# A change to a kernel

A Trainium2 kernel in Tile. Each change is traced through the code before it is run; then its result is given, and at the end why.

## The inputs

From the reference program:

~~~python
D_MODEL = 1024
BATCH = 1
SEQ = 512
DEPTH = 2
MLA_HEADS = 4
MLA_Q_LORA = 384
MLA_KV_LORA = 256
MLA_NOPE_DIM = 128
MLA_ROPE_DIM = 64
MLA_V_DIM = 128
MLA_WIDTH = MLA_HEADS * MLA_V_DIM
ROPE_THETA = 10000.0
Q_BLOCK = 128
MLSTM_HEADS = 4
MLSTM_HEAD_DIM = 64
MLSTM_WIDTH = MLSTM_HEADS * MLSTM_HEAD_DIM
MLSTM_CONV = 5
MLSTM_CHUNK = 64
FNET_GROUPS = 4
FNET_GROUP_DIM = 64
FNET_WIDTH = FNET_GROUPS * FNET_GROUP_DIM
MIX_WIDTH = MLA_WIDTH + MLSTM_WIDTH + FNET_WIDTH
IN_SPLITS = (MLA_Q_LORA, MLA_KV_LORA, MLA_ROPE_DIM, MLSTM_WIDTH, MLSTM_WIDTH, MLSTM_WIDTH, 4 * MLSTM_HEADS, FNET_WIDTH)
D_IN = MLA_Q_LORA + MLA_KV_LORA + MLA_ROPE_DIM + 3 * MLSTM_WIDTH + 4 * MLSTM_HEADS + FNET_WIDTH
D_FF = 2816
PLE_DIM = 256
EPS = 1e-6
kernel_name = 'hybrid_mla_mlstm_fnet_macaron_encoder'
~~~

The reference program's inputs, by name, type and shape:

~~~text
x: float32 [1, 512, 1024]
p: float32 [2, 1, 512, 256]
positions: int32 [1, 512]
ffn1_norm: float32 [2, 1024]
ffn1_w_gate: float32 [2, 1024, 2816]
ffn1_w_up: float32 [2, 1024, 2816]
ffn1_w_down: float32 [2, 2816, 1024]
mix_norm: float32 [2, 1024]
w_in: float32 [2, 1024, 1744]
mla_q_norm: float32 [2, 384]
mla_w_uq: float32 [2, 384, 768]
mla_kv_norm: float32 [2, 256]
mla_w_ukv: float32 [2, 256, 1024]
mlstm_conv_w: float32 [2, 5, 256]
mlstm_conv_b: float32 [2, 256]
mlstm_w_q: float32 [2, 4, 64, 64]
mlstm_w_k: float32 [2, 4, 64, 64]
mlstm_i_bias: float32 [2, 2, 4]
mlstm_f_bias: float32 [2, 2, 4]
mlstm_head_norm: float32 [2, 256]
mlstm_skip: float32 [2, 256]
fnet_w: float32 [2, 4, 64, 64]
fnet_b: float32 [2, 256]
w_out: float32 [2, 1024, 1024]
ffn2_norm: float32 [2, 1024]
ffn2_w_gate: float32 [2, 1024, 2816]
ffn2_w_up: float32 [2, 1024, 2816]
ffn2_w_down: float32 [2, 2816, 1024]
ple_gate_norm: float32 [2, 1024]
ple_w_gate: float32 [2, 1024, 1024]
ple_w_proj: float32 [2, 256, 1024]
ple_post_norm: float32 [2, 1024]
final_norm: float32 [1024]
~~~

## The kernel

This version passes the check below. Parts that the changes do not touch are left out, as marked.

~~~python
import math
from contextlib import ExitStack
import numpy as np
import concourse.bass as bass
import concourse.tile as tile
from concourse import mybir
from concourse._compat import with_exitstack
F32 = mybir.dt.float32
F32R = mybir.dt.float32r
I32 = mybir.dt.int32
AF = mybir.ActivationFunctionType
ALU = mybir.AluOpType
AX = mybir.AxisListType
P = 128
L = 2
D = 1024
T = 512
NT = T // P
NK = D // P
DFF = 2816
NF = DFF // P
QL = 384
KVL = 256
NH = 4
PLE = 256
EPS = 1e-6
HALF = T // 2
LEAD = 5
H = T // 2
PLAIN = 3
PLAIN0 = 4
GROUPS = (5, 4, 4, 4, 5)
NA = max(GROUPS) + 1
QD = 6
NB = HALF + 2
CHUNK = 8 * P
MLA_SCALE = (128 + 64) ** -0.5
_G = {}
_off = 0
for _n, _w in (("ffn1", 8), ("mix", 8), ("ffn2", 8), ("pleg", 8), ("post", 8), ("qn", 3), ("kvn", 2),
               ("cw", 10), ("cb", 2), ("hn", 2), ("skip", 2), ("fb", 2), ("ifb", 16)):
    _G[_n] = (_off, _w)
    _off += _w
GW = _off
NG = L * GW + 8
C_ID = 0
C_ID2 = C_ID + P
C_DFT = C_ID2 + 64
C_INV = C_DFT + 2 * P
C_SGN = C_INV + 1
C_N = C_SGN + 1
TWO_PI = 2.0 * math.pi
_c1 = math.floor(TWO_PI * 2 ** 9) / 2 ** 9
_c2 = math.floor((TWO_PI - _c1) * 2 ** 21) / 2 ** 21
_c3 = TWO_PI - _c1 - _c2
CH = {}
_n = 0
def _chunks(name, count):
    global _n
    CH[name] = _n
    _n += count
_chunks("slab", 4)
_chunks("f1gu", 2 * NF)
_chunks("f1d", NF)
_chunks("inN", 3)
_chunks("inT", 10)
_chunks("inF", 2)
_chunks("small", 1)
_chunks("ukvv", 1)
_chunks("uqr", 2)
_chunks("ukq", NH)
_chunks("out", 8)
_chunks("f2gu", 2 * NF)
_chunks("f2d", NF)
_chunks("proj", 2)
_chunks("gate", 8)
NCH = _n
@with_exitstack
def trunk(ctx: ExitStack, tc, xT, pT, pos, W, gains, cst, dftc, out):
    nc = tc.nc
    pools = lambda name, bufs, **kw: ctx.enter_context(tc.tile_pool(name=name, bufs=bufs, **kw))
    cp = pools("cp", 1)
    hp = pools("hp", 1)
    xp = pools("xp", 1)
    wp = pools("wp", 3)
    sp = pools("sp", 2)
    ps = pools("ps", 4, space=bass.MemoryType.PSUM)
    def bank(tag="ps"):
        return ps.tile([P, T], F32, tag=tag, name=tag)
    mm = nc.tensor.matmul
    V, S, G = nc.vector, nc.scalar, nc.gpsimd
    gv = cp.tile([P, NG], F32, name="gv")
    nc.scalar.dma_start(gv, gains)
    cs = cp.tile([P, C_N], F32, name="cs")
    nc.gpsimd.dma_start(cs, cst)
    ident = cs[:, C_ID:C_ID + P]
    ones = cp.tile([P, 1], F32, name="ones")
    V.memset(ones, 1.0)
    ident2 = cp.tile([P, 64], F32R, name="ident2")
    def late_constants():
        S.copy(ident2, cs[:, C_ID2:C_ID2 + 64])
    def gcol(l, name, i=0):
        o, _ = _G[name]
        c = l * GW + o + i
        return gv[:, c:c + 1]
    def lo_of(lo, x, hi):
        V.tensor_tensor(lo, x, hi.bitcast(F32), op=ALU.subtract)
    def split(hi, lo, x):
        S.copy(hi, x)
        lo_of(lo, x, hi)
    def stream(l, c, width=CHUNK):
        raw = wp.tile([P, width], F32, tag="wraw", name="wraw", bufs=2)
        nc.sync.dma_start(raw, W[l, c, :, 0:width])
        hi = wp.tile([P, width], F32R, tag="whi", name="whi")
        lo = wp.tile([P, width], F32R, tag="wlo", name="wlo")
        split(hi, lo, raw)
        return hi, lo
    def mm3(o, wh, wl, xh, xl, first, last):
        mm(o, wh, xh, start=first, stop=False)
        mm(o, wh, xl, start=False, stop=False)
        mm(o, wl, xh, start=False, stop=last)
    def rsqrt(y, v, n):
        s = sp.tile([P, n], I32, tag="rs_i", name="rs_i")
        V.tensor_single_scalar(s, v.bitcast(I32), 1, op=ALU.arith_shift_right)
        g = sp.tile([P, n], I32, tag="rs_g", name="rs_g")
        V.tensor_scalar(g, s, -1.0, 1597463007.0, op0=ALU.mult, op1=ALU.add)
        g = g.bitcast(F32)
        for i in range(3):
            a = sp.tile([P, n], F32, tag="rs_a", name="rs_a")
            V.scalar_tensor_tensor(a, g, -0.5, g, op0=ALU.mult, op1=ALU.mult)
            V.tensor_tensor(a, a, v, op=ALU.mult)
            t = y if i == 2 else sp.tile([P, n], F32, tag="rs_y", name="rs_y")
            V.scalar_tensor_tensor(t, a, 1.5, g, op0=ALU.add, op1=ALU.mult)
            g = t
    class Norm:
        def __init__(self, n):
            self.n, self.acc, self.sqs = n, None, []
        def square(self, x):
            if self.acc is None:
                self.acc = sp.tile([P, T], F32, tag="sqacc", name="sqacc")
                S.activation(self.acc, x, AF.Square)
                self.sqs.append(None)
            else:
                sq = sp.tile([P, T], F32, tag="sq", name="sq", bufs=1)
                S.activation(sq, x, AF.Square)
                self.sqs.append(sq)
        def sum(self):
            sq = self.sqs.pop(0)
            if sq is not None:
                V.tensor_tensor(self.acc, self.acc, sq, op=ALU.add)
        def add(self, x):
            self.square(x)
            self.sum()
        def tok(self, by=None, pt=None):
            pt = bank("pm") if pt is None else pt
            for c in range(NT):
                mm(pt[:, c:c + 1], self.acc[:, c * P:(c + 1) * P], ones, start=True, stop=True)
            var = sp.tile([P, NT], F32, tag="var", name="var")
            r = sp.tile([P, NT], F32, tag="rtok", name="rtok", bufs=4)
            if by is None:
                V.tensor_scalar(var, pt[:, 0:NT], 1.0 / self.n, EPS, op0=ALU.mult, op1=ALU.add)
            else:
# ... lines 163 to 165 left out
            rsqrt(r, var, NT)
            if by is not None:
                V.tensor_tensor(r, r, by, op=ALU.mult)
            return r
        def bc(self, r, scale=1.0, pb=None):
            pb = bank("pm") if pb is None else pb
            for c in range(NT):
                nc.tensor.transpose(pb[:, c * P:(c + 1) * P], r[:, c:c + 1].to_broadcast([P, P]), ident)
            rb = sp.tile([P, T], F32, tag="rbc", name="rbc", bufs=3)
            S.activation(rb, pb, AF.Copy, scale=scale)
            return rb
    cosT = cp.tile([P, T], F32, name="cosT")
    sinT = cp.tile([P, T], F32, name="sinT")
    def rope_tables():
        def tile(tag, dt=F32, bufs=None):
            return sp.tile([P, T], dt, tag=tag, name="rope", bufs=bufs)
        pi = tile("sq", I32, 1)
        nc.scalar.dma_start(pi, pos)
        r = tile("rbc", bufs=3)
        V.tensor_copy(r, pi)
        V.tensor_scalar(r, r, cs[:, C_INV:C_INV + 1], None, op0=ALU.mult)
        k = tile("rbc", bufs=3)
        V.tensor_scalar(k, r, 1.0 / TWO_PI, None, op0=ALU.mult)
        big = 1.5 * 2.0 ** 23
        V.tensor_scalar(k, k, big, None, op0=ALU.add)
        V.tensor_scalar(k, k, -big, None, op0=ALU.add)
        k1 = tile("sqacc")
        big1 = 1.5 * 2.0 ** 34
        V.tensor_scalar(k1, k, big1, None, op0=ALU.add)
        V.tensor_scalar(k1, k1, -big1, None, op0=ALU.add)
        k0 = tile("sqacc")
        V.tensor_tensor(k0, k, k1, op=ALU.subtract)
        for m, cc in ((k1, _c1), (k0, _c1), (k1, _c2), (k0, _c2), (k, _c3)):
            V.scalar_tensor_tensor(r, m, -cc, r, op0=ALU.mult, op1=ALU.add)
        V.tensor_scalar(r, r, math.pi, -math.pi, op0=ALU.min, op1=ALU.max)
        yield
        sn = tile("sq", bufs=1)
        S.activation(sn, r, AF.Sin)
        S.activation(r, r, AF.Sin, scale=0.5)
        yield
        V.tensor_scalar(sinT, sn, cs[:, C_SGN:C_SGN + 1], None, op0=ALU.mult)
        V.tensor_tensor(r, r, r, op=ALU.mult)
        V.tensor_scalar(cosT, r, -2.0, 1.0, op0=ALU.mult, op1=ALU.add)
        yield
    h = hp.tile([P, NK, T], F32, name="h")
    class Stage:
        def __init__(self, g):
            self.g, self.norm = g, Norm(D)
            self.hi, self.lo = [None] * NK, [None] * NK
        def chunk(self, m, norm=True):
            self.high(m, norm)
            self.low(m, norm)
        def high(self, m, norm=True):
            xh = xp.tile([P, T], F32R, tag="xh", name="xh", bufs=NK)
            S.activation(xh, h[:, m], AF.Copy, scale=self.g(m))
            self.hi[m] = xh
            if norm:
                self.norm.square(h[:, m])
        def low(self, m, norm=True):
            xl = xp.tile([P, T], F32R, tag="xl", name="xl", bufs=NK)
            V.scalar_tensor_tensor(xl, h[:, m], self.g(m), self.hi[m].bitcast(F32), op0=ALU.mult, op1=ALU.subtract)
            self.lo[m] = xl
            if norm:
                self.norm.sum()
        def tok(self):
            self.rt = self.norm.tok()
        def bc(self):
            self.rb = self.norm.bc(self.rt)
    def blocks(o, hi, lo, st, base=0, ks=range(NK)):
        for k in ks:
            b = slice((base + k) * P, (base + k + 1) * P)
            mm3(o, hi[:, b], lo[:, b], st.hi[k], st.lo[k], k == 0, k == NK - 1)
    def ffn(l, cgu, cd, st, nxt, first=False, late=False):
        with tc.tile_pool(name="ap", bufs=1) as ap, tc.manual_schedule():
            items, clock = [], [0.0]
            def item(us, run, tasks=()):
                items.append((clock[0], run, tasks))
                clock[0] += us
            def tile(tag, bufs, shape, dt=F32):
                return ap.tile([P] + shape, dt, tag=tag, name=tag, bufs=bufs)
            def qd(name="qd", dt=F32):
                return tile("qd", QD, [T], dt)
            def qa():
                return tile("qa", 4, [T])
            def pw():
                return tile("pw", 6, [2, T], F32R)
            LAST = NF - GROUPS[-1]
            acts = {}
            def act(f):
                if f not in acts:
                    acts[f] = tile("ah", NA, [T], F32R), tile("al", NA, [T], F32R)
                return acts[f]
            class Chunk:
                def __init__(self, c):
                    self.c, self.raw, self.hi, self.lo = c, None, None, None
                def load(self):
                    if self.raw is None:
                        self.raw = wp.tile([P, CHUNK], F32, tag="wraw", name="wraw", bufs=2)
                        nc.sync.dma_start(self.raw, W[l, self.c])
                def high(self, n=1):
                    if self.hi is None:
                        self.load()
                        self.hi = wp.tile([P, CHUNK], F32R, tag="whi", name="whi")
                        for i in range(n):
                            b = slice(i * CHUNK // n, (i + 1) * CHUNK // n)
                            S.copy(self.hi[:, b], self.raw[:, b])
                def low(self):
                    if self.lo is None:
                        self.high()
                        self.lo = wp.tile([P, CHUNK], F32R, tag="wlo", name="wlo")
                        lo_of(self.lo, self.raw, self.hi)
                def tasks(self, n=1, lead=12.0):
                    def prep():
                        self.high(n)
                        self.low()
                    return [(lead + 6.0, self.load), (lead, prep)]
            np0 = PLAIN0 if first else PLAIN
            Th, Tl = [], []
            xgs, ts, side = {}, {}, []
            def step():
                for x in list(side):
                    if next(x, None) is None:
                        side.remove(x)
            def gated(f):
                ps2 = pairs[f]
                t = qa()
                V.tensor_tensor(t, ps2[0], st.rb, op=ALU.mult)
                S.activation(t, t, AF.Silu)
                yield True
                V.tensor_tensor(t, ps2[1], t, op=ALU.mult)
                ah, al = act(f)
                S.copy(ah, t)
                yield True
                lo_of(al, t, ah)
            def quarters(i):
                xg = xgs[i] = tile("pw", 6, [2, T])
                for j in range(2):
                    S.activation(xg[:, j], h[:, i + 4 * j], AF.Copy, scale=st.g(i + 4 * j))
                t = ts[i] = tile("pw", 6, [4, H])
                b11, b12, b22 = xg[:, 0, 0:H], xg[:, 0, H:T], xg[:, 1, H:T]
                G.tensor_tensor(t[:, 0], b11, b12, op=ALU.subtract)
                G.tensor_tensor(t[:, 1], b22, b12, op=ALU.subtract)
            def combined(i):
                xg, t = xgs.pop(i), ts[i]
                V.scalar_tensor_tensor(t[:, 2], t[:, 0], -1.0, xg[:, 1, H:T], op0=ALU.mult, op1=ALU.subtract)
                V.scalar_tensor_tensor(t[:, 3], t[:, 2], -1.0, xg[:, 1, 0:H], op0=ALU.mult, op1=ALU.subtract)
            def combined_high(i):
                Th.append(tile("th", 4, [4, H], F32R))
                S.copy(Th[i], ts[i])
            def combined_low(i):
                Tl.append(tile("tl", 4, [4, H], F32R))
                lo_of(Tl[i], ts.pop(i), Th[i])
            def gate(f):
                side.append(gated(f))
                next(side[-1])
            pairs = []
            chunks = [Chunk(cgu + n) for n in range(2 * np0)]
            norm_bank = []
            def tok():
                norm_bank.append(bank("pm"))
                st.rt = st.norm.tok(pt=norm_bank[0])
            def bc():
                st.rb = st.norm.bc(st.rt, pb=norm_bank[0])
            def plain(n, ks=range(NK)):
                if n % 2 == 0 and 0 in ks:
                    pairs.append((bank("ps"), bank("pm")))
                blocks(pairs[n // 2][n % 2], chunks[n].hi, chunks[n].lo, st, ks=ks)
            def beside(n):
                if n + 2 < 2 * np0:
                    chunks[n + 2].high()
                if n + 1 < 2 * np0:
                    chunks[n + 1].low()
            def slabs():
                pairs.extend([(bank("ps"), bank("pm")) for _ in range(2)])
                raws, his, los = [], [], []
                half = lambda x, k: x[k // 2][:, k % 2 * T:(k % 2 + 1) * T]
                def load(k):
                    if k % 2 == 0:
                        raws.append(wp.tile([P, CHUNK], F32, tag="wraw", name="wraw", bufs=2))
                    nc.sync.dma_start(half(raws, k), W[l, CH["slab"] + k // 2, :, k % 2 * T:(k % 2 + 1) * T])
                for m in range(3):
                    nc.scalar.dma_start(h[:, m], xT[:, m])
                for k in range(4):
                    load(k)
                    if k:
                        nc.sync.dma_start(h[:, k + 2], xT[:, k + 2])
                for m in range(6, NK):
                    nc.sync.dma_start(h[:, m], xT[:, m])
                for k in range(NK):
                    if k in (2, 4):
                        load(k + 2)
                        load(k + 3)
                    if k % 2 == 0:
                        his.append(wp.tile([P, CHUNK], F32R, tag="whi", name="whi"))
                        los.append(wp.tile([P, CHUNK], F32R, tag="wlo", name="wlo"))
                    st.high(k, norm=False)
                    S.copy(half(his, k), half(raws, k))
                    st.low(k, norm=False)
                    lo_of(half(los, k), half(raws, k), half(his, k))
                    st.norm.square(h[:, k])
                    st.norm.sum()
                    if k >= 6:
                        combined_high(k - 6)
                    if k >= 4:
                        quarters(k - 4)
                    if k >= 6:
                        combined_low(k - 6)
                    if k >= 5:
                        combined(k - 5)
                    for i in range(4):
                        b = slice(i * P, (i + 1) * P)
                        mm3(pairs[i // 2][i % 2], half(his, k)[:, b], half(los, k)[:, b], st.hi[k], st.lo[k],
                            k == 0, k == NK - 1)
                    if k == 6:
                        chunks[4].high()
                chunks[4].low()
                chunks[5].high()
                tok()
            def opening(n):
                def run():
                    plain(n)
                    beside(n)
                    if n == 4:
                        combined(3)
                    if n < 6:
                        combined_high(n - 2)
                    step()
                    for f in {5: (0, 1), 6: (2,), 7: (3,)}.get(n, ()):
                        gate(f)
                    if n < 6:
                        combined_low(n - 2)
                    if n == 4:
                        bc()
                return run
            def opening2():
                for ks in (range(NK - 1), range(NK - 1, NK)):
                    plain(0, ks)
                    plain(1, ks)
                chunks[2].high()
                chunks[2].low()
                quarters(0)
                quarters(1)
                for i in range(2):
                    combined(i)
                    combined_high(i)
                for i in range(2):
                    combined_low(i)
                tok()
                chunks[3].high()
            def later(n):
                def run():
                    plain(n)
                    beside(n)
                    if n == 2:
                        quarters(2)
                        quarters(3)
                    if n in (2, 3):
                        combined(n)
                        combined_high(n)
                    step()
                    if late and n == 5:
                        step()
                    for f in (range(n - 3, n - 2), {4: (0, 1), 5: (2,)}.get(n, ()))[late]:
                        if f >= 0:
                            gate(f)
                    if n in (2, 3):
                        combined_low(n)
                    if n == 2 + late:
                        bc()
                return run
            loads = lambda n: [(18.0, chunks[n].load)]
            if first:
                item(22.4, slabs)
                for n in range(4, 2 * np0):
                    item(5.6, opening(n), loads(n))
            else:
                def prepare():
                    for n in range(2):
                        chunks[n].high()
                        chunks[n].low()
                item(11.2, opening2, [(19.0, lambda: (chunks[0].load(), chunks[1].load())), (18.0, prepare)])
                for n in range(2, 2 * np0):
                    item(5.6, later(n), loads(n))
            U = {}
            def parts(u, src):
                p = U[u]["w", src] = pw()
                S.copy(p[:, 0], U[u][src])
                lo_of(p[:, 1], U[u][src], p[:, 0])
            def load(u, name, half, add=None):
                up = W[l, cgu + 2 * u + 1]
                gate = W[l, cgu + 2 * u]
                def dma():
                    U[u][name] = qd()
                    nc.sync.dma_start(U[u][name], up[:, half * T:(half + 1) * T])
                def acc():
                    nc.gpsimd.dma_start(U[u][name], up[:, T:2 * T] if add == "A22" else gate[:, 0:T],
                                        accum_op=ALU.add)
                return [(24.0, dma), (17.0, acc)] if add else [(17.0, dma)]
            def sums(u):
                d = U[u]
                raw = d["gate"].raw
                d["S2"] = qa()
                V.tensor_tensor(d["S2"], raw[:, 0:T], d["S1"], op=ALU.add)
                d["S4"] = qa()
                V.tensor_tensor(d["S4"], raw[:, T:2 * T], d["S2"], op=ALU.add)
            def right(name):
                if name in ("B11", "B21", "B22"):
                    k0, c = {"B11": (0, 0), "B21": (4, 0), "B22": (4, H)}[name]
                    return [(st.hi[k0 + i][:, c:c + H], st.lo[k0 + i][:, c:c + H]) for i in range(4)]
                j = ("T1", "T3", "T2", "T4").index(name)
                return [(Th[i][:, j], Tl[i][:, j]) for i in range(4)]
            def product(u, o, wh, wl, name, first):
                for i, (bh, bl) in enumerate(right(name)):
                    b = slice(i * P, (i + 1) * P)
                    for j, (x, y) in enumerate(((wh, bh), (wh, bl), (wl, bh))):
                        mm(U[u][o], x[:, b], y, start=first and i + j == 0, stop=i == 3 and j == 2,
                           skip_group_check=not first)
            def small(tag):
                return tile(tag, 2, [H])
            h1, h2 = slice(0, H), slice(H, T)
            def finish(u):
                d = U[u]
                S.activation(d["g2"], d["g2"], AF.Silu)
                G.tensor_tensor(d["g2"], d["g2"], d["c22"], op=ALU.mult)
            def finish2(u):
                d = U.pop(u)
                ah, al = act(u)
                split(ah[:, h2], al[:, h2], d["g2"])
            def p1(u):
                U[u] = {"gate": Chunk(cgu + 2 * u)}
                def run():
                    d = U[u]
                    d["B"] = bank("ps")[:, 0:H]
                    hi, lo = d["gate"].hi, d["gate"].lo
                    product(u, "B", hi[:, 0:T], lo[:, 0:T], "B11", True)
                    d["g1"] = small("g1")
                    S.copy(d["g1"], d["B"])
                    step()
                return run, U[u]["gate"].tasks(2, 10.1)
            def p5(u):
                def run():
                    d = U[u]
                    d["E"] = bank("ps")[:, 0:H]
                    p = d["w", "S1"]
                    product(u, "E", p[:, 0], p[:, 1], "T1", True)
                    step()
                def prep():
                    parts(u, "S1")
                    sums(u)
                return run, load(u, "S1", 0, "A22") + [(7.0, prep)]
            def p2(u, after=None):
                def run():
                    d = U[u]
                    d["A"] = bank("pm")[:, 0:H]
                    hi, lo = d["gate"].hi, d["gate"].lo
                    product(u, "A", hi[:, T:2 * T], lo[:, T:2 * T], "B21", True)
                    V.tensor_tensor(d["g1"], d["g1"], d["A"], op=ALU.add)
                    G.tensor_tensor(d["g1"], d["g1"], st.rb[:, h1], op=ALU.mult)
                    step()
                    if after is not None:
                        finish2(after)
                return run, []
            def p6(u):
                def run():
                    d = U[u]
                    p = d["w", "S2"]
                    product(u, "B", p[:, 0], p[:, 1], "T2", False)
                    d["g2"] = small("g2")
                    S.copy(d["g2"], d["B"])
                return run, [(7.0, lambda: parts(u, "S2"))]
            def p7(u, after=None):
                def run():
                    d = U[u]
                    p = d["w", "S3"]
                    product(u, "B", p[:, 0], p[:, 1], "T3", False)
                    d["c22"] = small("c22")
                    S.copy(d["c22"], d["B"])
                    V.scalar_tensor_tensor(d["c22"], d["E"], -1.0, d["c22"], op0=ALU.mult, op1=ALU.subtract)
                    S.activation(d["g1"], d["g1"], AF.Silu)
                    if u >= LAST:
                        G.tensor_tensor(d["g1"], d["g1"], st.rb[:, h1], op=ALU.mult)
                        G.tensor_tensor(d["c22"], d["c22"], st.rb[:, h2], op=ALU.mult)
                    if after is not None:
                        finish(after)
                return run, load(u, "S3", 0, "A11") + [(7.0, lambda: parts(u, "S3"))]
            def p4(u):
                def run():
                    d = U[u]
                    p = d["w", "A22"]
                    product(u, "B", p[:, 0], p[:, 1], "T4", False)
                    V.scalar_tensor_tensor(d["g1"], d["B"], -1.0, d["g1"], op0=ALU.mult, op1=ALU.mult)
                    ah, al = act(u)
                    split(ah[:, h1], al[:, h1], d["g1"])
                return run, load(u, "A22", 1) + [(7.0, lambda: parts(u, "A22"))]
            def p3(u):
                def run():
                    d = U[u]
                    p = d["w", "S4"]
                    product(u, "E", p[:, 0], p[:, 1], "B22", False)
                    V.tensor_tensor(d["g2"], d["g2"], d["E"], op=ALU.add)
                    G.tensor_tensor(d["g2"], d["g2"], st.rb[:, h2], op=ALU.mult)
                return run, [(7.0, lambda: parts(u, "S4"))]
            pys = {}
            def flush(m, last):
                y = pys.pop(m)
                if not last:
                    py, y = y, qa()
                    V.tensor_tensor(y, py, st.rb, op=ALU.mult)
                V.scalar_tensor_tensor(h[:, m], y, 0.5, h[:, m], op0=ALU.mult, op1=ALU.add)
                if last:
                    nxt.high(m)
                    if m:
                        nxt.low(m - 1)
                    if m == NK - 1:
                        nxt.low(m)
            def down(f0, nf, pieces, last):
                ws = {}
                for m, a, b in pieces:
                    tasks, new = [], []
                    for j in range((m * nf + a) // 8, (m * nf + b - 1) // 8 + 1):
                        if j not in ws:
                            ws[j] = Chunk(cd + f0 + j)
                            tasks += ws[j].tasks(lead=8.0)
                    def run(m=m, a=a, b=b):
                        if a == 0:
                            pys[m] = bank("pm" if m % 2 or last and m < 4 else "ps")
                        for i in range(a, b):
                            w = ws[(m * nf + i) // 8]
                            c = slice((m * nf + i) % 8 * P, ((m * nf + i) % 8 + 1) * P)
                            mm3(pys[m], w.hi[:, c], w.lo[:, c], *acts[f0 + i], i == 0, i == nf - 1)
                        if b == nf:
                            flush(m, last)
                    yield 0.7 * (b - a), run, tasks
            def put(us, rt):
                item(us, *rt)
            SL = 1.434
            put(SL, p1(np0))
            put(SL, p5(np0))
            put(SL, p2(np0))
            g, f0 = 0, 0
            for u in range(np0, NF - 1):
                prev = u - 1 if u > np0 else None
                put(SL, p6(u))
                put(SL, p1(u + 1))
                put(SL, p7(u, prev))
                put(SL, p5(u + 1))
                put(SL, p4(u))
                put(SL, p2(u + 1, prev))
                put(SL, p3(u))
                if u == f0 + GROUPS[g]:
                    rope = rope_tables() if first and g == 0 else None
                    for m, x in enumerate(down(f0, GROUPS[g], [(m, 0, GROUPS[g]) for m in range(NK)], False)):
                        item(*x)
                        if rope and m in (0, 4, 6):
                            if m == 0:
                                item(0.0, late_constants)
                            item(0.0, lambda rope=rope: next(rope))
                    f0 += GROUPS[g]
                    g += 1
            u, n = NF - 1, GROUPS[g]
            order = [(0, 0, 2), (1, 0, 2), (0, 2, n - 1), (1, 2, n - 1), (2, 0, n - 1),
                     (0, n - 1, n), (1, n - 1, n), (2, n - 1, n), (3, 0, n)]
            ds = list(down(f0, n, order + [(m, 0, n) for m in range(4, NK)], True))
            put(SL, p6(u))
            item(*ds[0])
            put(SL, p7(u, u - 1))
# ... lines 632 to 640 left out
            for t0, run, _ in items:
                while tasks and tasks[0][0] <= t0:
                    tasks.pop(0)[2]()
                run()
    def mix(l, st, nxt):
        with tc.tile_pool(name="mp", bufs=1) as mp, tc.manual_schedule(engines={mybir.EngineType.PE}):
            SLOTS = {"t2": 5, "tm": 3, "w1": 6, "sx": 4, "cx": 4, "m": 8, "hs": 2, "lat": 10}
            def t2(name, tag="t2", dt=F32):
                return mp.tile([P, T], dt, tag=tag, name=name, bufs=SLOTS[tag])
            def pair(name, tag):
                return t2(name + "h", tag, F32R), t2(name + "l", tag, F32R)
            def xpair():
                return (xp.tile([P, T], F32R, tag="xh", name="xh", bufs=NK),
                        xp.tile([P, T], F32R, tag="xl", name="xl", bufs=NK))
            def inT(i, tag="ps"):
                wh, wl = stream(l, CH["inT"] + i)
                pt = bank(tag)
                blocks(pt, wh, wl, st)
                return pt
            ys = [None] * NK
            def tokens(first, n, width, after=()):
                per = -(-NK // n)
                pns = [bank() for _ in range(NT)]
                for k in range(NK):
                    if k % per == 0:
                        wh, wl = stream(l, first + k // per, width * min(per, NK - k))
                    b = slice((k % per) * width, (k % per + 1) * width)
                    for c in range(NT):
# ... lines 669 to 676 left out
            va = mp.tile([P, NT, NH, 65], F32, name="va")
            V.memset(va[:, :, :, 64:65], 1.0)
            g16 = mp.tile([P, NT, 16], F32, name="g16")
# ... lines 680 to 691 left out
            na = mp.tile([P, NT, 8], F32, name="na")
# ... lines 693 to 695 left out
            gp = mp.tile([P, NT, 2, 2, 32], F32, name="gp")
# ... lines 697 to 701 left out
            def row(name):
                return t2(name, "w1")[0:64]
# ... lines 704 to 719 left out
            mprev = mp.tile([64, NT], F32, name="mprev")
# ... lines 721 to 725 left out
            blm = mp.tile([64, NT], F32, name="blm")
            V.tensor_tensor(blm[0:32], b3[0:32, :, P - 1], m3[0:32, :, P - 1], op=ALU.subtract)
            V.tensor_tensor(blm[32:64], b3[32:64, :, 0], m3[32:64, :, 0], op=ALU.subtract)
            dec = mp.tile([64, NT], F32, name="dec")
            V.tensor_tensor(dec, blm, mprev, op=ALU.add)
            S.activation(dec, dec, AF.Exp)
            rhl = mp.tile([P, T], F32R, name="rhl")
# ... lines 733 to 741 left out
            def latent_in(pt, nm, fs, tag):
                f = t2("lat", tag)
                S.copy(f, pt)
                nm.add(pt)
                fs.append(f)
            def latent_out(fs, rb, gname):
                out = []
                for j, f in enumerate(fs):
                    V.scalar_tensor_tensor(f, f, gcol(l, gname, j), rb, op0=ALU.mult, op1=ALU.mult)
                    out.append(pair("lat", "lat"))
                    split(*out[j], f)
                return out
            def halves_swapped(src):
                rot = t2("rot")
                for q in range(4):
                    nc.scalar.dma_start(rot[32 * q:32 * q + 32], src[32 * (q ^ 1):32 * (q ^ 1) + 32])
                return rot
            def rope(src, rot):
                V.tensor_tensor(src, src, cosT, op=ALU.mult)
                V.tensor_tensor(rot, rot, sinT, op=ALU.mult)
                V.tensor_tensor(src, src, rot, op=ALU.add)
# ... lines 763 to 767 left out
            for n, z in ((1, qa), (2, qb)):
# ... lines 769 to 773 left out
                for a in range(n):
                    dst = mp.tile([P, NT, 2, 4], F32, name="col%d%d" % (n, a))
# ... lines 776 to 781 left out
            colN = mp.tile([P, NT, 2, 4], F32, name="colN")
# ... lines 783 to 789 left out
            decN = mp.tile([P, 4, NT], F32, name="decN")
# ... lines 791 to 852 left out
            warm = sp.tile([P, 1], F32, tag="mxs", name="warm", bufs=4)
            S.activation(warm, xc[1][:, 0:1], AF.Exp, scale=0.0)
            def gate_out(j):
                pt = inT(2 + j)
                s = t2("sg", "sx")
                V.tensor_tensor(s, pt, st.rb, op=ALU.mult)
                sg.append(s)
            Cst = [mp.tile([P, NT, 2, 65], F32, name="cst%d" % j) for j in range(2)]
            blk = mp.tile([P, 6, 2, 65], F32, name="blk")
            tis = mp.tile([P, 6, 2, 65], F32, name="tis")
            G.memset(blk, 0.0)
            def states(d, j):
# ... lines 865 to 869 left out
                for i, c in enumerate(order):
                    for e in range(2):
                        mm(pu[64 * e:64 * e + 64, 65 * i:65 * i + 65], kw[:, c, e], va[:, c, 2 * j + e],
                           start=True, stop=True)
                step = 1 if d == 0 else -1
                for i, c in enumerate(order):
                    u = pu[:, 65 * i:65 * i + 65]
                    if i == 0:
                        V.tensor_copy(Cst[j][:, c + step, d], u)
                    else:
                        V.scalar_tensor_tensor(Cst[j][:, c + step, d], Cst[j][:, c, d],
                                               decN[:, 2 * d + j, c:c + 1], u, op0=ALU.mult, op1=ALU.add)
            pSs, Es, hNs, hs = {}, {}, {}, []
# ... lines 883 to 895 left out
            def similar(hd):
                j, e = hd // 2, hd % 2
                er = slice(64 * e, 64 * e + 64)
                pS = pSs[hd] = bank("pm")
                for c in range(NT):
                    ts = slice(c * P, (c + 1) * P)
                    mm(pS[:, ts], kT[j][er, ts], qT[j][er, ts], start=True, stop=True)
            def decay(hd, d):
                pr = bank("ps")
                mm(pr, ident2[:, 32 * d + hd:32 * d + hd + 1].to_broadcast([P, P]), rhl, start=True, stop=True)
                E = t2("E", "tm")
# ... lines 907 to 915 left out
            def outputs(hd, d):
                j, e = hd // 2, hd % 2
                if d == 0:
                    hNs[hd] = mp.tile([P, 2, NT, 65], F32, tag="hN", name="hN", bufs=2)
# ... lines 920 to 931 left out
                den = sp.tile([P, 2, NT], F32, tag="den", name="den")
# ... lines 933 to 942 left out
            def spectral_weights():
                dh, dl = [], []
                for i in range(2):
                    raw = wp.tile([P, NT * NB], F32, tag="wraw", name="wraw", bufs=2)
                    nc.sync.dma_start(raw, dftc[i])
                    a = wp.tile([P, NT * NB], F32R, tag="whi", name="whi")
                    b = wp.tile([P, NT * NB], F32R, tag="wlo", name="wlo")
# ... lines 950 to 962 left out
            def over_time(j, i):
                pu = bank()
                for c in range(NT):
                    b = slice(c * NB, (c + 1) * NB)
                    zb = slice((c % 2) * 256 + j * P, (c % 2) * 256 + (j + 1) * P)
                    zh, zl = zs[c // 2]
                    mm3(pu[:, 0:NB], zh[:, zb], zl[:, zb], dh[i][:, b], dl[i][:, b], c == 0, c == NT - 1)
                uh, ul = pair("u", "t2" if i + j == 2 else "cx")
                split(uh[:, 0:NB], ul[:, 0:NB], pu[:, 0:NB])
                us[j, i] = uh, ul
            def over_features(j, i):
                mb = slice((2 * j + i) * P, (2 * j + i + 1) * P)
                uh, ul = us[j, i]
                pe = E2[j, i] = bank()
                mm3(pe[:, 0:NB], mhl[0][:, mb], mhl[1][:, mb], uh[:, 0:NB], ul[:, 0:NB], True, True)
            def mirrored(j):
                even, odd = E2[j, 0], E2[j, 1]
                os = t2("os")
                S.copy(os[:, 0:NB], odd[:, 0:NB])
                y = t2("yf")
                fb = gcol(l, "fb", j)
                V.scalar_tensor_tensor(y[:, 0:HALF + 1], even[:, 0:HALF + 1], fb, os[:, 0:HALF + 1],
                                       op0=ALU.add, op1=ALU.subtract)
                V.scalar_tensor_tensor(y[:, T - 1:HALF:-1], even[:, 1:HALF], fb, os[:, 1:HALF],
                                       op0=ALU.add, op1=ALU.add)
                ys[6 + j] = pair("y", "cx")
                split(*ys[6 + j], y)
            def head_norm():
                ssq = sp.tile([P, 4 * NT], F32, tag="ssq", name="ssq")
# ... lines 992 to 997 left out
                rr = sp.tile([P, 4 * NT], F32, tag="rr", name="rr")
# ... lines 999 to 1003 left out
            def gated_out(j):
                pt = bank("pm")
                for c in range(NT):
                    nc.tensor.transpose(pt[:, c * P:(c + 1) * P], hs[j][:, c * P:(c + 1) * P], ident)
                y = t2("ym", "tm")
                V.scalar_tensor_tensor(y, pt, gcol(l, "hn", j), xc[j], op0=ALU.mult, op1=ALU.add)
                V.tensor_tensor(y, y, sg[j], op=ALU.mult)
                ys[4 + j] = pair("y", "sx")
                split(*ys[4 + j], y)
            def up(wh, wl, base, src):
                pt = bank()
                for j in range(len(src)):
                    b = slice((base + j) * P, (base + j + 1) * P)
                    mm3(pt, wh[:, b], wl[:, b], src[j][0], src[j][1], j == 0, j == len(src) - 1)
                return pt
            kqs, qr, vs, probs, turned, pys = [], [], [], {}, {}, {}
            def ups(hd, w=None):
                wh, wl = w or stream(l, CH["ukq"] + hd, 640)
                k, q = xpair(), xpair()
                split(*k, up(wh, wl, 0, ck))
                split(*q, up(wh, wl, 2, cq))
                kqs.append((k, q))
            def rotary(i):
                wh, wl = stream(l, CH["uqr"] + i, 384)
                pt = up(wh, wl, 0, cq)
                f = t2("f")
                S.copy(f, pt)
                return f, halves_swapped(f)
            def rotated(f, rot):
                rope(f, rot)
                for e in range(2):
                    q = t2("qr", "w1", F32R)
                    src = f[64 * e:64 * e + 64]
                    S.copy(q[0:64], src)
                    lo_of(q[64:128], src, q[0:64])
                    qr.append(q)
            def value(c):
                pt = bank()
                ts = slice(c * P, (c + 1) * P)
                for j in range(2):
                    b = slice(j * T, (j + 1) * T)
                    mm3(pt, ck[j][0][:, ts], ck[j][1][:, ts], vw[0][:, b], vw[1][:, b], j == 0, j == 1)
                v = xpair()
                split(*v, pt)
                vs.append(v)
            def score(hd, c):
# ... lines 1050 to 1055 left out
                mx = sp.tile([P, 1], F32, tag="mxs", name="mxs", bufs=4)
                V.tensor_reduce(mx, pS, axis=AX.X, op=ALU.max, negate=True)
                pr = t2("prob", "m")
                sm = sp.tile([P, 1], F32, tag="sms", name="sms", bufs=4)
# ... lines 1060 to 1066 left out
            def turn(hd, kt):
                pt = bank()
                for c in range(NT):
                    nc.tensor.transpose(pt[:, c * P:(c + 1) * P], probs[hd, c][:, kt * P:(kt + 1) * P], ident)
                turned[hd, kt] = pair("p", "t2")
                split(*turned[hd, kt], pt)
            def apply(hd, kt):
                if kt == 0:
                    pys[hd] = bank()
                b = slice(hd * P, (hd + 1) * P)
                mm3(pys[hd], vs[kt][0][:, b], vs[kt][1][:, b], *turned[hd, kt], kt == 0, kt == NT - 1)
                if kt == NT - 1:
                    ys[hd] = pair("y", ("hs", "tm", "lat", "lat")[hd])
                    split(*ys[hd], pys[hd])
            def output(m, ks, po=None):
                if po is None:
                    po = bank("pm" if m % 2 else "ps")
                    wos[m] = stream(l, CH["out"] + m)
                wh, wl = wos[m]
                for k in ks:
                    b = slice(k * P, (k + 1) * P)
                    mm3(po, wh[:, b], wl[:, b], ys[k][0], ys[k][1], k == 6, k == 3)
                if k == 3:
                    V.tensor_tensor(h[:, m], h[:, m], po, op=ALU.add)
                    nxt.chunk(m)
                return po
# ... lines 1093 to 1150 left out
            for i, (hd, c) in enumerate(pairs):
# ... lines 1152 to 1162 left out
                if i in (1, 5):
                    ups(2 + i // 4)
                if hd == 3 and c in (0, 2):
                    po = output(0, (6, 7, 4, 5) if c == 0 else (0, 1, 2), po)
            apply(*pairs[-1])
# ... lines 1168 to 1172 left out
    def ple(l, st, nxt):
        with tc.tile_pool(name="pp", bufs=2) as pp, tc.manual_schedule(engines={mybir.EngineType.PE}):
            raw = wp.tile([P, 2 * T], F32, tag="wraw", name="wraw", bufs=2)
            nc.sync.dma_start(raw, pT[l])
            ph = wp.tile([P, 2 * T], F32R, tag="whi", name="whi")
            pl = wp.tile([P, 2 * T], F32R, tag="wlo", name="wlo")
# ... lines 1179 to 1182 left out
            for m in range(NK):
# ... lines 1184 to 1189 left out
                e = pp.tile([P, T], F32, tag="e", name="e", bufs=NK)
# ... lines 1191 to 1193 left out
            def gate(i, pg, ts):
                t = pp.tile([P, T], F32, tag="t", name="t")[:, ts]
                V.tensor_tensor(t, pg, st.rb[:, ts], op=ALU.mult)
                S.activation(t, t, AF.Sigmoid)
                V.tensor_tensor(t, t, es[i][:, ts], op=ALU.mult)
                V.tensor_tensor(h[:, i, ts], h[:, i, ts], t, op=ALU.add)
            def post(r, pb=None):
                rb = nm.bc(r, pb=pb)
                for i in range(NK):
                    V.scalar_tensor_tensor(es[i], es[i], gcol(l, "post", i), rb, op0=ALU.mult, op1=ALU.mult)
            if nxt is not None:
                pgs = []
                for m in range(NK):
                    gh, gl = stream(l, CH["gate"] + m)
                    pgs.append(bank("pm" if m % 2 else "ps"))
                    blocks(pgs[m], gh, gl, st)
# ... lines 1210 to 1215 left out
                    for i in ((), (), (0, 1, 2), (m,))[min(m, 3)]:
                        gate(i, pgs[i], slice(0, T))
                        nxt(i)
                return
            def fg(m):
                return gv[:, L * GW + m:L * GW + m + 1]
# ... lines 1222 to 1224 left out
            def final_tok(b):
                pt = bank("pm")
                for c in range(NT // 2):
                    cs2 = slice(c * P, (c + 1) * P)
                    mm(pt[:, c:c + 1], accs[b][:, cs2], ones, start=True, stop=False)
                    for i, sq in enumerate(sqs[b]):
                        mm(pt[:, c:c + 1], sq[:, cs2], ones, start=False, stop=i == 1)
                var = sp.tile([P, NT], F32, tag="var", name="var")[:, 0:NT // 2]
                V.tensor_scalar(var, pt[:, 0:NT // 2], 1.0 / D, EPS, op0=ALU.mult, op1=ALU.add)
                r = sp.tile([P, NT], F32, tag="rtok", name="rtok", bufs=4)
                rsqrt(r[:, 0:NT // 2], var, NT // 2)
                rs.append(r)
            def final_out(b):
                pb = bank("pm")
                for c in range(NT // 2):
                    nc.tensor.transpose(pb[:, c * P:(c + 1) * P], rs[b][:, c:c + 1].to_broadcast([P, P]), ident)
                pb = pb[:, 0:T // 2]
                for i, (m, n) in enumerate(((0, 4), (4, 7), (7, 8))):
                    x = h[:, m:n, half[b]]
                    if n < NK:
                        V.tensor_tensor(x, x, pb.unsqueeze(1).to_broadcast([P, n - m, T // 2]), op=ALU.mult)
                    else:
                        V.scalar_tensor_tensor(x[:, 0], x[:, 0], fg(m), pb, op0=ALU.mult, op1=ALU.mult)
                    (nc.scalar if i % 2 else nc.sync).dma_start(out[:, m:n, half[b]], x)
            for b in range(2):
                pgs = []
                acc = pp.tile([P, T // 2], F32, tag="acc", name="acc")
                accs.append(acc)
                for m in range(NK):
                    if b == 0:
                        raw = pp.tile([P, CHUNK], F32, tag="gr", name="gr", bufs=3)
                        nc.sync.dma_start(raw, W[l, CH["gate"] + m])
                        gw.append((pp.tile([P, CHUNK], F32R, tag="gh", name="gh", bufs=NK),
                                   pp.tile([P, CHUNK], F32R, tag="gl", name="gl", bufs=NK)))
                        split(*gw[m], raw)
                    pgs.append(bank("pm" if m % 2 else "ps")[:, 0:T // 2])
                    for k in range(NK):
                        kb = slice(k * P, (k + 1) * P)
                        mm3(pgs[m], gw[m][0][:, kb], gw[m][1][:, kb], st.hi[k][:, half[b]], st.lo[k][:, half[b]],
                            k == 0, k == NK - 1)
                    if b == 0 and m in (0, 3):
                        norm_banks.append(bank("pm"))
                    if b == 0 and m == 0:
                        st.rt = st.norm.tok(pt=norm_banks[0])
                    if b == 0 and m == 3:
                        st.rb = st.norm.bc(st.rt, pb=norm_banks[0])
                        r = nm.tok(pt=norm_banks[1])
                    if b == 0 and m == 5:
                        post(r, norm_banks[1])
                    if b == 1 and m == 4:
                        final_tok(0)
                    if b == 1 and m == 6:
                        final_out(0)
                    for i in (range(6) if m == 5 else range(max(6, m), m + 1)) if b == 0 else (m,):
                        gate(i, pgs[i], half[b])
                        sq = acc if i == 0 else pp.tile([P, T // 2], F32, tag="sq", name="sq")
                        S.activation(sq, h[:, i, half[b]], AF.Square)
# ... lines 1282 to 1289 left out
    def stage(l, name):
        return Stage(lambda m: gcol(l, name, m))
    warm = bank("pm")
    S.copy(sp.tile([P, 1], F32, tag="mxs", name="table", bufs=4), ones)
# ... lines 1294 to 1296 left out
    for l in range(L):
# ... lines 1298 to 1301 left out
        st = stage(l + 1, "ffn1") if l + 1 < L else None
        ple(l, s_pl, st and st.chunk)
def _lhs(w):
    k, m = w.shape
    return w.reshape(k // P, P, m // P, P).transpose(2, 1, 0, 3).reshape(m // P, P, k)
def _rhs(w):
    k, n = w.shape
    return w.reshape(k // P, P, n).transpose(1, 0, 2).reshape(P, -1)
def _cols(v):
    return v.reshape(-1, P).T
def _pack(a):
    W = np.zeros((L, NCH, P, CHUNK), np.float32)
    gains = np.zeros((P, NG), np.float32)
    for l in range(L):
        def put(name, i, blk):
            W[l, CH[name] + i, :, :blk.shape[1]] = blk
# ... lines 1318 to 1340 left out
        tiles = _lhs(np.concatenate([mx, mo, ckv, kr, kr, cq], 1))
# ... lines 1342 to 1368 left out
        for m in range(NK):
            put("gate", m, t[m])
        for n, v in (("ffn1", a["ffn1_norm"][l]), ("mix", a["mix_norm"][l]), ("ffn2", a["ffn2_norm"][l]),
                     ("pleg", a["ple_gate_norm"][l]), ("post", a["ple_post_norm"][l]), ("qn", a["mla_q_norm"][l]),
# ... lines 1373 to 1382 left out
def _constants():
    cst = np.zeros((P, C_N), np.float64)
    cst[:, C_ID:C_ID + P] = np.eye(P)
    cst[:, C_ID2:C_ID2 + 64] = np.tile(np.eye(64), (2, 1))
# ... lines 1387 to 1399 left out
def kernel(**inputs):
# ... lines 1401 to 1414 left out
    args = [nc.dram_tensor(f"in_{n}", v.shape, mybir.dt.from_np(v.dtype), kind="ExternalInput").ap()
            for n, v in arrays.items()]
    args.append(nc.dram_tensor("out_0", (P, NK, T), F32, kind="ExternalOutput").ap())
# ... lines 1418 to 1423 left out
~~~

## The check

Each version is built for the chip and then run in the instruction-level simulator with its race detector on. The run must end, and the outputs must be finite and agree with the reference within bounds. A version can fail by a data race, a semaphore race, a deadlock, NaN or inf, wrong values, a read of memory that it has not written, or a refusal by the build. The simulator fills memory that was never written with NaN and refuses most reads of bytes that still belong to an earlier tile. Tile gives a tile its slot at its first write; tiles of one tag take their slots in the order in which the code first writes them, while other ready work may be reordered; a deadlock over slots is found when the kernel is built. The race detector takes semaphore waits and drains, with what follows from them, as order. Queue order serves between TensorE's matmuls and transposes, except in the row-tile case below; on another engine it does not order a compute instruction's write after an earlier compute instruction's read, whatever the distance. It also counts as data races, when nothing orders them, two engines on one PSUM bank and 32-partition quadrant, reads included; two matmuls from different row tiles of one tiling mode into one bank and quadrant; and two Pool instructions in which different Q7 cores both read or both write the same 16 partitions, the cores being counted from each operand's start partition. A wait on an engine's compute instruction covers its earlier compute instructions. Most reads of SBUF or PSUM bytes last written under another tensor's name are refused, padding included.

## Change 1, to the kernel above

~~~diff
--- before.py
+++ after.py
@@ -27,8 +27,8 @@
 HALF = T // 2
 LEAD = 5
 H = T // 2
-PLAIN = 3
-PLAIN0 = 4
+PLAIN = 2
+PLAIN0 = 3
 GROUPS = (5, 4, 4, 4, 5)
 NA = max(GROUPS) + 1
 QD = 6
@@ -279,7 +279,7 @@
                         self.high(n)
                         self.low()
                     return [(lead + 6.0, self.load), (lead, prep)]
-            np0 = PLAIN0 if first else PLAIN
+            np0 = PLAIN0 if first or late else PLAIN
             Th, Tl = [], []
             xgs, ts, side = {}, {}, []
             def step():
@@ -318,6 +318,13 @@
             def gate(f):
                 side.append(gated(f))
                 next(side[-1])
+            S1, S2, S3 = 100, 101, 102
+            plan = ({5: (0, 1), S1: (None, None, 2), S2: (None,), S3: (None,)} if first else
+                    {4: (0, 1), 5: (None, None, 2), S1: (None,), S2: (None,)} if late else
+                    {3: (None, 0), S1: (None, 1), S2: (None,), S3: (None,)})
+            def gating(n):
+                for f in plan.get(n, ()):
+                    step() if f is None else gate(f)
             pairs = []
             chunks = [Chunk(cgu + n) for n in range(2 * np0)]
             norm_bank = []
@@ -389,9 +396,7 @@
                         combined(3)
                     if n < 6:
                         combined_high(n - 2)
-                    step()
-                    for f in {5: (0, 1), 6: (2,), 7: (3,)}.get(n, ()):
-                        gate(f)
+                    gating(n)
                     if n < 6:
                         combined_low(n - 2)
                     if n == 4:
@@ -422,12 +427,7 @@
                     if n in (2, 3):
                         combined(n)
                         combined_high(n)
-                    step()
-                    if late and n == 5:
-                        step()
-                    for f in (range(n - 3, n - 2), {4: (0, 1), 5: (2,)}.get(n, ()))[late]:
-                        if f >= 0:
-                            gate(f)
+                    gating(n)
                     if n in (2, 3):
                         combined_low(n)
                     if n == 2 + late:
@@ -500,7 +500,8 @@
                     product(u, "B", hi[:, 0:T], lo[:, 0:T], "B11", True)
                     d["g1"] = small("g1")
                     S.copy(d["g1"], d["B"])
-                    step()
+                    if u == np0:
+                        gating(S1)
                 return run, U[u]["gate"].tasks(2, 10.1)
             def p5(u):
                 def run():
@@ -508,7 +509,8 @@
                     d["E"] = bank("ps")[:, 0:H]
                     p = d["w", "S1"]
                     product(u, "E", p[:, 0], p[:, 1], "T1", True)
-                    step()
+                    if u == np0:
+                        gating(S2)
                 def prep():
                     parts(u, "S1")
                     sums(u)
@@ -521,7 +523,8 @@
                     product(u, "A", hi[:, T:2 * T], lo[:, T:2 * T], "B21", True)
                     V.tensor_tensor(d["g1"], d["g1"], d["A"], op=ALU.add)
                     G.tensor_tensor(d["g1"], d["g1"], st.rb[:, h1], op=ALU.mult)
-                    step()
+                    if u == np0:
+                        gating(S3)
                     if after is not None:
                         finish2(after)
                 return run, []
~~~

### Trace

1. Hunks in order.
- `PLAIN` goes 3→2 and `PLAIN0` 4→3: number of plain units, hence lengths of `chunks`, `pairs`, and the first seven-product unit.
- `np0` takes `PLAIN0` when `first or late`.
- New `plan` and `gating(n)`: `None` runs `step()`, a number runs `gate(f)`. Touches tags `qa`, `ah`, `al` and the pairs' banks.
- `opening`, `later`: the step and gate code becomes `gating(n)`.
- `p1`, `p5`, `p2`: `step()` becomes `gating(S1/S2/S3)` only at `u == np0`.

2. Three modes follow: first np0=3, late np0=3 (as before), other np0=2. The call lines (1298 to 1301) are left out. For late, the old code at n=4 did one empty step, then gates 0 and 1; at n=5 two steps and gate 2; then steps in p1, p5 and an empty one in p2. The new plan `{4: (0, 1), 5: (None, None, 2), S1: (None,), S2: (None,)}` issues the same instructions. This mode is unaltered.

3. Does every generator finish? `gated` has three parts, run by the gate and two steps.
- First: n=5 gates 0 and 1. S1 runs parts two and three of both, then gate 2. S2 and S3 finish 2.
- Other: n=3 gates 0. S1 is 0's second part and gate 1. S2 is 0's third part and 1's second. S3 is 1's third.

All acts 0..np0-1 are written by `p2(np0)`, and the first `down` comes only at u=5. `step` iterates `list(side)`, so removal is harmless.

4. Is `st.rb` set, and are the pairs written, before they are read? First: `bc()` at n=4, gates at n=5; pair 2 is complete after `plain(5)` and gated in S1. Other: `bc()` runs at `n == 2 + late` = 2, gate 0 at n=3, and pair 1 is complete after `plain(3)`, read at S1. Both hold. `p2` also reads `st.rb[:, h1]`, later still.

5. Indices into the shorter `chunks`. First: six entries; slabs uses 4 and 5; `beside(4)` does only `chunks[5].low()`, `beside(5)` nothing. Other: four entries; `opening2` uses 2 and 3, `beside(2)` lowers 3. No index overruns, and each chunk gets hi and lo before its `plain`.

6. Are Th and Tl complete when T1 is first read in `p5(np0)`? First: highs 0 and 1 in slabs, 2 at n=4 and 3 at n=5, with `combined(3)` at n=4. Other: 0 and 1 in opening2, 2 at n=2, 3 at n=3. The append order is 0..3 in both, and the lows follow inside the same items. The matrices are ready.

7. PSUM, first. `ps`: pairs 0, 1, 2, then B(3) makes four. E(3) is the fifth; pair 0's gate bank was read by gate(0) at n=5. B(4) and E(4) need pairs 1 and 2, read at n=5 and S1. `pm`: pairs 0, 1, norm, pair 2 make four after the warm bank. A(3) needs one; the step in S1 already issued `V.tensor_tensor(t, ps2[1], t...)` for pairs 0 and 1. Other: `ps` is pairs 0, 1, B(2), E(2); B(3) takes pair 0's, read at n=3. `pm` is pair 0, norm, pair 1, A(2). No tile waits for a later reader.

8. Tasks (sorting is in lines 632 to 640, left out; the printed pop loop compares `tasks[0][0] <= t0`, so time order is assumed). First: items at 0, 22.4, 28.0, p1(3) 33.6, p5(3) 35.03, p2(3) 36.47. Gate 3 loads at 17.5, after slabs, in c4's `wraw` slot, whose low closes slabs. Gate 4 loads at 23.24, before item 28.0; c5's low ran in `beside(4)`. `sums(3)` at 28.03 runs before 33.6 and reads gate 3's raw; the load that reuses it comes at 33.27. `whi`/`wlo` for gates 3, 4 and 5 reuse slab 3, c4 and c5, all multiplied earlier.

9. The same for other: items 0, 11.2, 16.8, p1(2) 22.4, p5(2) 23.83, p2(2) 25.27. Chunks 2 and 3 load at -6.8 and -1.2, after `prepare` at -18 frees both raws. c3's `whi` is the fourth of three slots, and c0 was last read by the `plain(0)` earlier in opening2. Gate 2 loads at 6.3 (c2 lowered in opening2), gate 3 at 12.04, before item 16.8 and after `beside(2)`; gate 4 at 22.07, after `sums(2)` at 16.83. The slots turn over.

10. Can `qa` with 4 slots lock? First: t0, t1 at n=5, then S2(3), S4(3) from the task before 33.6 fill it. S1 runs two steps before gate 2, so t0 and t1 are done when t2 asks. `sums(4)` at 35.2 needs two: of the slots of t0, t1 and S2(3), whose `parts` ran at 30.9, t2 leaves two. Other: t0, S2(2), S4(2), t1 are four; `sums(3)` at 24.0, before 25.27, finds t0 done at S2 and S2(2) split at 19.7. This is the tightest place, and it clears.

11. `pw`, 6 slots. First: after slabs t2, t3 and xg3 live; they go at n=4 and n=5, and the first `parts` comes at 28.03, thus after opening(5). Other: all quarters are gone after later(3), with `parts` at 16.83, after item 16.8. `qd`: the first's sixth tile is S1(5) at 28.24; the seventh, A22(4), at 36.68 follows `parts(3, "S1")`. Neither blocks.

12. Values: units 3 (first) and 2 (other) change method. Might `_pack` (partly left out) store plain and seven-product units differently? Check the algebra with stored up rows a21, a22: S1=a21+a22, S2=A11+S1, S3=A11+a21, t0=b11-b12, t2=b12-b11-b22. `-E-B` equals a21·b12+a22·b22, and `-B` after T4 equals a21·b11+a22·b21. The up weights are therefore used unnegated, in the k order `plain` reads: halves 0:T and T:2T are k 0..3 and 4..7. One layout serves both. Scaling of the up part by rb is left to `flush` for these units, since both are below LAST=17.

13. Acts: `ah` and `al` have 6 slots; acts 0..5 are first written before the first down, in increasing order, and act 6 after it. GROUPS and rope placement at u=5 do not move. Operands are of kinds already used: G takes only SBUF tiles, V one PSUM input each.

14. Weighing: no fault found. The riskiest new access is t2's `qa` slot in S1, closed by the two `None` entries before 2 in `S1: (None, None, 2)`; what remains open is the hidden task sort and call lines. The forecast is a pass.

Verdict before the run: it passes the check (chance of passing: 91 in 100).

### Result

The version passed the check.

## Why change 1 passed

A near version deadlocked:

~~~text
DeadlockException: Deadlock detected!
Tile qa_11148 (needed by I-11149, InstTensorTensor from kernel.py::470) is waiting for a slot of tag 'qa' (without tag= or offset=, a tile's tag is its name) of pool 'ap' (bufs=4); all of that tag's slots are held by qa_11083, qa_11112, qa_11115, qa_11146.
Tile wraw_11246 (needed by I-11247, InstDMACopy from kernel.py::264) is waiting for a slot of tag 'wraw' (without tag= or offset=, a tile's tag is its name) of pool 'wp' (bufs=2); all of that tag's slots are held by wraw_11029, wraw_11095.
If the tiles on a line above must be live at the same time, raise bufs= for their tag or give some of them another tag.
[cut]
~~~

From that version to this one:

~~~diff
--- before.py
+++ after.py
@@ -280,5 +280,5 @@
                         self.low()
                     return [(lead + 6.0, self.load), (lead, prep)]
-            np0 = PLAIN0 if first else PLAIN
+            np0 = PLAIN0 if first or late else PLAIN
             Th, Tl = [], []
             xgs, ts, side = {}, {}, []
@@ -321,5 +321,5 @@
             S1, S2, S3 = 100, 101, 102
             plan = ({5: (0, 1), S1: (None, None, 2), S2: (None,), S3: (None,)} if first else
-                    {S1: (0, 1), S2: (None,), S3: (None,)} if late else
+                    {4: (0, 1), 5: (None, None, 2), S1: (None,), S2: (None,)} if late else
                     {3: (None, 0), S1: (None, 1), S2: (None,), S3: (None,)})
             def gating(n):
~~~

The easiest place to break is tag `qa` (4 slots) when np0 is 2. Task `sums(3)`, due at 24.0, runs between `p5(2)` at 23.83 and `p2(2)` at 25.27, and first writes S2(3) and S4(3). Before it stand S2(2), S4(2), t0 and t1. `parts(2, "S2")` at 19.7 has finished S2(2); `parts(2, "S4")` comes only at 28.3. A second slot must come from t0, whose last read is `lo_of(al, t, ah)`. The plan `{3: (None, 0), S1: (None, 1), S2: (None,), ...}` issues that read at S2, just before the task.

The near version ran late stages with np0 2 and `{S1: (0, 1), S2: (None,), S3: (None,)}`. There both third parts wait for S3 inside `p2(2)`, behind `sums(3)`. S4(2), t0, t1 and S2(3) likely are qa_11083, qa_11112, qa_11115 and qa_11146, and S4(3) the waiting qa_11148; the message gives four holders but not their names in the code. The `wraw` line is likely a consequence. This version gives late np0 3 and gates at n=4 and n=5: t0 and t1 finish at n=5, before `sums(3)` at 28.03. The slot rule, first writes in code order with a slot held until its reads, is the checker's, and the message applies it; it decides together with `tc.manual_schedule()`, which keeps each engine's instructions in the order written, so that a read written behind a waiting write cannot go ahead of it.

The trace in hindsight. Step 10 decided it: it counted the four `qa` tiles for np0 2 and found t0 released at S2 before `sums(3)`, the very spot where the near version stuck. Step 14 named "t2's `qa` slot in S1" as riskiest, although step 10 had called the np0 2 case the tightest, and the near run sides with step 10. Steps 2, 8 and 12 leaned on left-out lines: the calls, the task sort and the packing. The pass settles these doubts for the simulator; a chip was not run.

To carry over. When gating work moves between items of a hand-ordered schedule, list for each mode the live tiles of the shared tag just before each task that takes two slots, and check that the last read of the tile to be replaced is issued before that task.
